# A change to a kernel

A Trainium2 kernel in raw Bass. Each change is traced through the code before it is run; then its result is given, and at the end why.

## The inputs

From the reference program:

~~~python
D_MODEL = 1024
BATCH = 1
SEQ = 1024
DEPTH = 1
DEC_BATCH = 8
DEC_SEQ = 4
PAST_LEN = 1024
PAGE_SIZE = 128
HEAD_DIM = 64
CONV_CH = D_MODEL // 4
CONV_WIDTH = 31
RWKV_HEADS = (3 * D_MODEL // 8) // HEAD_DIM
RWKV_DIM = RWKV_HEADS * HEAD_DIM
ATT_HEADS = (D_MODEL - CONV_CH - RWKV_DIM) // HEAD_DIM
ATT_DIM = ATT_HEADS * HEAD_DIM
MIX_DIM = CONV_CH + RWKV_DIM + ATT_DIM
DECAY_LORA = 64
AAA_LORA = 64
GATE_LORA = 128
CONV_COLS = 2 * CONV_CH
RWKV_COLS = 3 * RWKV_DIM + DECAY_LORA + AAA_LORA + GATE_LORA
ATT_COLS = 3 * ATT_DIM
IN_COLS = CONV_COLS + RWKV_COLS + ATT_COLS
ATT_BLOCK = 128
ATT_BIAS_INIT = -8.0
PEER_HEADS = 8
PEER_DK = 256
N_KEYS = 128
N_EXPERTS = N_KEYS * N_KEYS
PEER_TOPK = 16
PEER_BLOCK = 128
RMS_EPS = 1e-5
LN_EPS = 1e-5
GN_EPS = 64e-5
kernel_name = 'hymba_conv_rwkv7_stickbreak_peer_step'
~~~

The reference program's inputs, by name, type and shape:

~~~text
x_prompt: float32 [1, 1024, 1024]
x_sample: float32 [8, 4, 1024]
cache_k: float32 [1, 80, 128, 6, 64]
cache_v: float32 [1, 80, 128, 6, 64]
state_conv: float32 [1, 8, 30, 256]
state_shift: float32 [1, 8, 1408]
state_wkv: float32 [1, 8, 6, 64, 64]
page_table: int32 [8, 8]
norm1_g: float32 [1, 1024]
w_in: float32 [1, 1024, 3072]
conv_w: float32 [1, 31, 256]
conv_b: float32 [1, 256]
conv_ln_g: float32 [1, 256]
conv_ln_b: float32 [1, 256]
rwkv_mu: float32 [1, 1408]
rwkv_w0: float32 [1, 384]
rwkv_w_up: float32 [1, 64, 384]
rwkv_a0: float32 [1, 384]
rwkv_a_up: float32 [1, 64, 384]
rwkv_g_up: float32 [1, 128, 384]
rwkv_k_k: float32 [1, 384]
rwkv_k_a: float32 [1, 384]
rwkv_r_k: float32 [1, 6, 64]
rwkv_ln_g: float32 [1, 384]
rwkv_ln_b: float32 [1, 384]
att_bias: float32 [1, 6]
w_out: float32 [1, 1024, 1024]
norm2_g: float32 [1, 1024]
peer_w_query: float32 [1, 1024, 2048]
peer_sub_keys: float32 [1, 8, 2, 128, 128]
peer_u: float32 [1, 16384, 1024]
peer_v: float32 [1, 16384, 1024]
final_g: float32 [1024]
~~~

## The kernel

This version passes the check below. Parts that the changes do not touch are left out, as marked.

~~~python
import math
from contextlib import ExitStack
import numpy as np
import concourse.bass as bass
from concourse import mybir
F32 = mybir.dt.float32
U32 = mybir.dt.uint32
ALU = mybir.AluOpType
ACT = mybir.ActivationFunctionType
AX = mybir.AxisListType
P = 128
D = 1024
DC = D // P
SEQ = 1024
DB, DS = 8, 4
NS = DB * DS
T = SEQ + NS
NBLK = -(-T // P)
TP = NBLK * P
HD = 64
# ... lines 21 to 31 left out
CH = 64
NCH = SEQ // CH
SW = DS + 1
SC = SEQ + CH
PW = SC + 1
PAGE = 128
NPG = 1024 // PAGE
POOLN = 80
KEYS = 128
PH = 8
TOPK = 16
# ... lines 43 to 46 left out
class Steps:
    def __init__(self, sem, names):
        self.sem, self.names, self.next = sem, list(names), 0
    def did(self, ins, name):
        assert self.names[self.next % len(self.names)] == name, (self.names[self.next % len(self.names)], name)
        self.next += 1
        ins.then_inc(self.sem, 1)
    def at(self, name, turn=0):
        return turn * len(self.names) + self.names.index(name) + 1
class Chain:
    def __init__(self, eng, sem, base=0):
        self.eng, self.sem, self.base, self.n = eng, sem, base, 0
    def __call__(self, ins):
        self.n += 1
        ins.then_inc(self.sem, 1)
        self.eng.wait_ge(self.sem, self.base + self.n)
def project(nc, io, sb):
    with ExitStack() as ctx:
# ... lines 65 to 73 left out
        sem = lambda name: ctx.enter_context(nc.semaphore(name))
# ... lines 75 to 105 left out
        def _(act):
# ... lines 107 to 116 left out
            def keep(i, dest, off, turn):
                for s in range(3):
                    act.wait_ge(tile_done, 3 * turn + s + 1)
                    nc.scalar.activation(dest[:, bass.ds(3 * i + s, 1), off:off + 512], banks[2 * s][:, :],
                                         ACT.Copy).then_inc(act_free, 1)
# ... lines 122 to 125 left out
            for b in range(NBLK):
                n = min(P, T - b * P)
                act.wait_ge(v_done, b + 1)
                nc.scalar.activation(sb.vtok[0:n, b, :], banks[b % 6][0:n, 0:ATT], ACT.Copy).then_inc(v_kept, 1)
        @block.vector
        def _(dve):
            link = Chain(dve, dve_chain)
            nc.vector.memset(mean_of[:, :], 1.0 / D).then_inc(ones_set, 1)
# ... lines 134 to 195 left out
def attend_prompt(nc, io, sb):
# ... lines 197 to 199 left out
    R = 4
    with ExitStack() as ctx:
        t = lambda name, shape: ctx.enter_context(nc.sbuf_tensor(name, shape, F32))
        sem = lambda name: ctx.enter_context(nc.semaphore(name))
        HIST = KW - 1
        xp, xs = t("conv_rows", [P, CT, HIST + SEQ]), t("conv_rows_sample", [P, CT, DB, HIST + DS])
        gate, scaled = t("conv_gate", [P, SC]), t("conv_scaled", [P, 2, T])
# ... lines 207 to 215 left out
        ps = lambda name: ctx.enter_context(nc.psum_tensor(name, [P, QW], F32))
        Z = [[ps(f"z{h}{n}") for n in range(2)] for h in range(2)]
        A = [ps(f"later{h}") for h in range(2)]
        O = ps("att_out")
# ... lines 220 to 263 left out
        def _(pool):
            nc.gpsimd.memset(xp[:, :, 0:HIST], 0.0).then_inc(padded, 1)
            sample = lambda tile: tile[:, SEQ:SEQ + DB * SW].rearrange("p (b s) -> p b s", s=SW)[:, :, 1:SW]
            for c in range(CT):
                pool.wait_ge(sig_done, c + 1)
                nc.gpsimd.tensor_tensor(xp[:, c, HIST:], sb.prc[:, c, 1:1 + SEQ], gate[:, 0:SEQ], ALU.mult).then_inc(glu_done, 1)
                nc.gpsimd.tensor_tensor(xs[:, c, :, HIST:], sample(sb.prc[:, c, 1:PW]), sample(gate), ALU.mult).then_inc(glu_done, 1)
# ... lines 271 to 275 left out
            for to, rows, _ in tap(c, 0):
                nc.gpsimd.tensor_scalar(to, rows, cw[:, c, 0:1], aff[:, c, 0:1], ALU.mult, ALU.add).then_inc(taps, 1)
            for j in range(1, KW):
# ... lines 279 to 284 left out
                for to, _, product in tap(c, j):
                    nc.gpsimd.tensor_tensor(to, to, product, ALU.add).then_inc(taps, 1)
        @block.vector
        def _(dve):
            def logit(i, n):
# ... lines 290 to 293 left out
                nc.vector.tensor_scalar(zb[:, n % R, cols(n)[0]], Z[h][n // 2 % 2][:, cols(n)[0]], HD ** -0.5, bias2[:, h:h + 1],
                                        ALU.mult, ALU.add).then_inc(logit_done, 1)
# ... lines 296 to 303 left out
            def soft(i, n):
# ... lines 305 to 307 left out
                ins = nc.vector.tensor_tensor(w[:, n % R, on], w[:, n % R, on], zb[:, n % R, on], ALU.max)
                if kt * P // QW == qc:
                    masks[0] += 1
                    ins.then_inc(masked, 1)
                    dve.wait_ge(masked, i * NM + masks[0])
                    ins = nc.vector.tensor_tensor(w[:, n % R, part], w[:, n % R, part], seen[:, :], ALU.mult)
                ins.then_inc(soft_done, 1)
            def diff(i, n):
# ... lines 316 to 320 left out
                ins = nc.vector.tensor_tensor(a[:, n % R, on], zb[:, n % R, on], A[h][:, on], ALU.subtract)
                if kt * P // QW == qc:
                    masks[0] += 1
                    ins.then_inc(masked, 1)
                    dve.wait_ge(masked, i * NM + masks[0])
                    ins = nc.vector.tensor_tensor(a[:, n % R, part], a[:, n % R, part], cap[:, :], ALU.min)
                ins.then_inc(diff_done, 1)
            PAIR_TAPS = (KW - 1) // PA
            def convolve(i, m):
                j = i * PAIR_TAPS + (m + 1)
                dve.wait_ge(taps_dve, 2 * j)
                for to, rows, _ in tap(0, j):
                    nc.vector.scalar_tensor_tensor(to, rows, cw[:, 0, bass.ds(j, 1)], to, ALU.mult, ALU.add).then_inc(taps_dve, 1)
# ... lines 334 to 338 left out
            for to, rows, _ in tap(0, 0):
                nc.vector.tensor_scalar(to, rows, cw[:, 0, 0:1], aff[:, 0, 0:1], ALU.mult, ALU.add).then_inc(taps_dve, 1)
            with dve.Fori(0, PA) as i:
                nc.vector.tensor_copy(q[:, :], sb.qk[:, bass.ds(i, 1), 0:SEQ]).then_inc(q_staged, 1)
                nc.vector.tensor_copy(k[:, :], sb.qk[:, bass.ds(i + PA, 1), 0:SEQ]).then_inc(q_staged, 1)
                nc.vector.tensor_copy(bias2[:, :], bias[:, bass.ds(2 * i, 2)]).then_inc(q_staged, 1)
# ... lines 345 to 358 left out
        def _(act):
            for c in range(CT):
                if c:
                    act.wait_ge(glu_done, 2 * c)
                nc.scalar.activation(gate[:, :], sb.prc[:, CT + c, 1:PW], ACT.Sigmoid).then_inc(sig_done, 1)
            nc.scalar.preload_act_table_set("natural_log_exp_and_others")
            with act.Fori(0, PA) as i:
                nc.scalar.activation(v[:, :, :], sb.vtok[:, 0:SEQ // P, bass.ds(i * P, P)], ACT.Copy).then_inc(v_staged, 1)
                for n in range(-2, U):
# ... lines 368 to 376 left out
                    for qc in range(QCS):
                        if n == min(last_of[qc] + 2, U - 1):
                            act.wait_ge(pv_done, i * U + last_of[qc] + 1)
                            nc.scalar.activation(sb.mix[:, bass.ds(i + DC - PA, 1), qc * QW:(qc + 1) * QW], O[:, :],
                                                 ACT.Copy).then_inc(out_kept, 1)
        @block.tensor
        def _(pe):
            def score(i, n):
                qc, kt, h = units[n]
                if n >= 4:
                    pe.wait_ge(logit_done, i * U + n - 4 + 1)
                on = cols(n)[0]
                nc.tensor.matmul(Z[h][n // 2 % 2][:, on], k[h * HD:(h + 1) * HD, kt * P:(kt + 1) * P],
                                 q[h * HD:(h + 1) * HD, qc * QW + on.start:(qc + 1) * QW], start=True, stop=True).then_inc(z_done, 1)
            def later(i, n):
# ... lines 392 to 395 left out
                for on, new in parts(n):
                    ins = nc.tensor.matmul(A[h][:, on], tri[:, :], w[:, n % R, on], start=new, stop=True, skip_group_check=True)
                ins.then_inc(sum_done, 1)
            def value(i, n):
# ... lines 400 to 407 left out
                for on, new in parts(n):
                    ins = nc.tensor.matmul(O[h * HD:(h + 1) * HD, on], v[:, kt, h * HD:(h + 1) * HD], a[:, n % R, on],
                                           start=new, stop=kt == 0, skip_group_check=True)
                ins.then_inc(pv_done, 1)
# ... lines 412 to 422 left out
def norm_convolution(nc, io, sb):
    with ExitStack() as ctx:
        t = lambda name, shape: ctx.enter_context(nc.sbuf_tensor(name, shape, F32))
        sem = lambda name: ctx.enter_context(nc.semaphore(name))
# ... lines 427 to 441 left out
        def _(act):
# ... lines 443 to 450 left out
            for c in range(CT):
                act.wait_ge(normed, c + 1)
                nc.scalar.activation(sq[:, c, :], y[:, c, 0:T], ACT.Sigmoid, bias=aff[:, c, 2:3],
                                     scale=aff[:, c, 1:2]).then_inc(silu_done, 1)
        @block.vector
        def _(dve):
# ... lines 457 to 471 left out
            for c in range(CT):
                dve.wait_ge(silu_done, c + 1)
                nc.vector.tensor_scalar(y[:, c, 0:T], y[:, c, 0:T], aff[:, c, 1:2], aff[:, c, 2:3],
                                        ALU.mult, ALU.add).then_inc(mixed, 1)
# ... lines 476 to 491 left out
def prepare_rwkv(nc, io, sb):
    with ExitStack() as ctx:
        t = lambda name, shape: ctx.enter_context(nc.sbuf_tensor(name, shape, F32))
        sem = lambda name: ctx.enter_context(nc.semaphore(name))
# ... lines 496 to 501 left out
        lw, aa, cs, before, sq, pw = (t(n, [P, SC]) for n in ("log_decay", "aaa", "log_product", "log_before", "k_sq", "product"))
# ... lines 503 to 507 left out
        V = Steps(sem("rw_dve"), ["scale", "scan", "before", "kraw", "root", "recip", "kk", "am", "knew", "b", "bon", "bonv",
# ... lines 509 to 547 left out
                V.did(nc.vector.tensor_scalar(lw[:, :], lw[:, :], -math.exp(-0.5), None, ALU.mult), "scale")
# ... lines 549 to 551 left out
                V.did(nc.vector.tensor_tensor(before[:, :], cs[:, :], lw[:, :], ALU.subtract), "before")
# ... lines 553 to 624 left out
def scan_rwkv(nc, io, sb):
    with ExitStack() as ctx:
        t = lambda name, shape: ctx.enter_context(nc.sbuf_tensor(name, shape, F32))
        sem = lambda name: ctx.enter_context(nc.semaphore(name))
# ... lines 629 to 632 left out
        eye = t("eye", [P, HD])
# ... lines 634 to 648 left out
        TURNS = NCH // 2
# ... lines 650 to 668 left out
        def last_turn(eng, sets_, name, c, sample):
            s = prompt_sets[sets_]
            eng.wait_ge(s.sem, s.at(name, TURNS - 1 if sample else c - 1))
        chunk_of = lambda c, s, sample: NCH if sample else 2 * c + s
        @block.sync
        def _(sp):
            sp.dma_start(eye[:, :], io["eye2"]).then_inc(const_in, 16)
# ... lines 676 to 679 left out
            sp.wait_ge(V.sem, V.at("state1", TURNS - 1))
# ... lines 681 to 737 left out
        def _(dve):
            def turn(c, V, A, G, E, slots, first, sample):
# ... lines 740 to 769 left out
                if sample:
                    for i in range(PR):
# ... lines 772 to 775 left out
                        nc.vector.tensor_reduce(w0[:, i, :], spread[:, :, :].rearrange("p b v -> p v b"), AX.X, ALU.add).then_inc(AB, 1)
                        dve.wait_ge(AB, 2 * i + 2)
                    at(E, "w0")
                    nc.vector.tensor_tensor(w0[:, :, :], w0[:, :, :], pv(0), ALU.add).then_inc(AB, 1)
                    at(A, "nu0")
                    at(A, "vk0")
                    for i in range(PR):
# ... lines 783 to 788 left out
                        nc.vector.tensor_tensor(s0[:, i, :, :], s0[:, i, :, :], B[(6, 7, 5)[i]][:, :].rearrange("p (b v) -> p b v", v=HD),
                                                ALU.add).then_inc(S2, 1)
# ... lines 791 to 818 left out
                def at(st, name):
                    pe.wait_ge(st.sem, st.at(name, c))
                    pe.sem_inc(sb.passed, 1)
# ... lines 822 to 924 left out
def finish_rwkv(nc, io, sb):
    with ExitStack() as ctx:
        t = lambda name, shape: ctx.enter_context(nc.sbuf_tensor(name, shape, F32))
        sem = lambda name: ctx.enter_context(nc.semaphore(name))
# ... lines 929 to 937 left out
        A = Steps(sem("gn_act"), ["gate", "sq", "root"])
        E = Steps(sem("gn_pe"), ["mean", "gate", "var"])
# ... lines 940 to 968 left out
        def _(act):
            nc.scalar.activation(sb.prc[:, GA, 1:PW], sb.prc[:, GA, 1:PW], ACT.Sigmoid).then_inc(sig, 1)
            for i in range(PR):
                if i:
                    act.wait_ge(V.sem, V.at("gated", i - 1))
                act.wait_ge(E.sem, E.at("gate", i))
# ... lines 975 to 1003 left out
def attend_sample(nc, io, sb):
    NK = NPG + 1
    HQ = AH * DS
    with ExitStack() as ctx:
        t = lambda name, shape, dt=F32: ctx.enter_context(nc.sbuf_tensor(name, shape, dt))
        sem = lambda name: ctx.enter_context(nc.semaphore(name))
        kp, vp = t("k_pages", [P, 2, NPG, ATT]), t("v_pages", [P, 2, NPG, ATT])
        pages, row, k_rows, v_rows = t("pages", [P, DB * NPG], mybir.dt.int32), t("row", [P, 1]), t("s_k_rows", [P, 2, NPG], U32), t("s_v_rows", [P, 2, NPG], U32)
# ... lines 1012 to 1020 left out
        k_in, v_in = [sem(f"s_k_in{n}") for n in range(2)], [sem(f"s_v_in{n}") for n in range(2)]
# ... lines 1022 to 1047 left out
        def _(pool):
            def gather(dst, table, rows, s, arrive):
                pool.sem_inc(sb.passed, 1)
                for g in range(NPG):
                    pool.indirect_dma_start(out=dst[:, s, g, :], out_offset=None, in_=io[table],
                                            in_offset=bass.IndirectOffsetOnAxis(ap=rows[:, s, g:g + 1], axis=0)).then_inc(arrive[s], 16)
# ... lines 1054 to 1070 left out
        def _(dve):
# ... lines 1072 to 1075 left out
            def page_rows(rows, b, s, done):
                nc.vector.tensor_scalar(rows[:, s, :], pages[:, bass.ds(b * NPG, NPG)], float(PAGE), row[:, 0:1],
                                        ALU.mult, ALU.add).then_inc(done, 1)
# ... lines 1079 to 1095 left out
            def body(b, half, s):
# ... lines 1097 to 1100 left out
                if has_next(b, 1):
                    if not first(b):
                        dve.wait_ge(v_in[1 - s], 16 * NPG * (half + s))
# ... lines 1104 to 1138 left out
        def _(act):
            nc.scalar.preload_act_table_set("natural_log_exp_and_others")
            def keep(b):
                for g in range(1, NPG, 2):
                    act.wait_ge(turned, b * NPG + g + 1)
                    nc.scalar.activation(kt[:, g % 3, :], turn[g % 3][:, 0:ATT], ACT.Copy).then_inc(kept[1], 1)
# ... lines 1145 to 1163 left out
        def _(pe):
# ... lines 1165 to 1186 left out
            def body(b, half, s):
# ... lines 1188 to 1193 left out
                pe.wait_ge(v_in[s], 16 * NPG * (half + 1))
# ... lines 1195 to 1203 left out
def close_mixer(nc, io, sb):
    with ExitStack() as ctx:
        t = lambda name, shape: ctx.enter_context(nc.sbuf_tensor(name, shape, F32))
        sem = lambda name: ctx.enter_context(nc.semaphore(name))
        wo, x, h2, h2t = t("w_out", [P, DC, D]), t("x_rows", [P, 2, D]), t("h2_rows", [P, 2, D]), t("h2_turned", [P, 2, DC, P])
        g2, junk, ident = t("g2", [P, D]), t("close_junk", [P, D]), t("close_ident", [P, P])
        ssq, rstd = t("ssq", [P, 2]), t("close_rstd", [P, 2])
        Y = [[ctx.enter_context(nc.psum_tensor(f"close_y{s}{n}", [P, 512], F32)) for n in range(2)] for s in range(2)]
# ... lines 1212 to 1215 left out
        V = Steps(sem("cl_dve"), ["x0", "x1", "recip", "h2"])
# ... lines 1217 to 1220 left out
        def _(sp):
# ... lines 1222 to 1225 left out
            for b in range(NBLK + 1):
# ... lines 1227 to 1231 left out
                if b:
                    s = (b - 1) % 2
                    sp.wait_ge(V.sem, V.at("h2", b - 1))
                    sp.dma_start(io["x1"][b - 1], x[:, s, :]).then_inc(x_out[s], 16)
                    sp.dma_start(io["h2"][b - 1], h2[:, s, :]).then_inc(x_out[s], 16)
# ... lines 1237 to 1256 left out
                V.did(nc.vector.scalar_tensor_tensor(h2[:, s, :], x[:, s, :], rstd[:, s:s + 1], g2[:, :], ALU.mult, ALU.mult), "h2")
        @block.scalar
        def _(act):
            for b in range(NBLK):
                s = b % 2
                act.wait_ge(V.sem, V.at("x1", b))
                A.did(nc.scalar.activation(junk[:, :], x[:, s, :], ACT.Square, accum_out=ssq[:, s:s + 1]), "ssq")
                act.wait_ge(A.sem, A.at("ssq", b))
                A.did(nc.scalar.activation(rstd[:, s:s + 1], ssq[:, s:s + 1], ACT.Sqrt, bias=sb.eps[:, 0:1], scale=1.0 / D), "root")
                act.wait_ge(ET.sem, ET.at("turn", b))
                for n in range(2):
                    A.did(nc.scalar.activation(h2t[:, s, 4 * n:4 * n + 4, :], TR[s][n][:, :], ACT.Copy), f"t{n}")
        @block.tensor
        def _(pe):
            pe.wait_ge(const_in, 16 * (DC + 2))
            pe.wait_ge(pad_set, P // NS - 1)
            def turn(b):
                s = b % 2
                pe.wait_ge(V.sem, V.at("h2", b))
# ... lines 1276 to 1278 left out
                for c in range(DC):
                    last = nc.tensor.transpose(TR[s][c // 4][:, c % 4 * P:(c % 4 + 1) * P], h2[:, s, c * P:(c + 1) * P], ident[:, :])
                ET.did(last, "turn")
            for b in range(NBLK):
# ... lines 1283 to 1285 left out
                for n in range(2):
                    for c in range(DC):
                        last = nc.tensor.matmul(Y[s][n][:, :], sb.mix[:, c, b * P:(b + 1) * P], wo[:, c, n * 512:(n + 1) * 512],
                                                start=c == 0, stop=c == DC - 1)
                E.did(last, "y")
                if b:
# ... lines 1292 to 1299 stand in the diff
    TURNS = NBLK * PH
    GR = P // NS
    last = lambda b: b == NBLK - 1
# ... lines 1303 to 1316 stand in the diff
        sc, work = t_("scores", [P, 2, 2, KEYS]), t_("scores_left", [P, KEYS])
        best, where, wheref = t_("best", [P, 2, TOPK]), t_("where", [P, 2, TOPK], U32), t_("where_f", [P, 2, TOPK])
        cand, left = t_("cand", [P, TOPK, TOPK]), t_("cand_left", [P, TOPK * TOPK])
        top, pos = t_("top", [P, TOPK]), t_("pos", [P, TOPK], U32)
        part, partf = t_("pos_part", [P, 2, TOPK], U32), t_("pos_part_f", [P, 2, TOPK])
# ... lines 1322 to 1329 stand in the diff
        Y = [[ps(f"peer_y{s}{n}") for n in range(2)] for s in range(2)]
        S = [ps(f"peer_s{n}") for n in range(2)]
# ... lines 1332 to 1339 stand in the diff
        summed, y_ready, y_out = sem("p_summed"), sem("y_ready"), sem("y_out")
        C = Steps(sem("choice"), [n + str(side) for side in range(2) for n in ("max_a", "at_a", "left", "max_b", "at_b")]
                  + ["where_f", "cand", "top_a", "neg", "pos_a", "cand_left", "top_b", "pos_b", "first", "second", "parts_f"]
                  + [n + str(side) for side in range(2) for n in ("same", "marked", "pick")] + ["expert"])
        G = Steps(sem("gates"), ["recip", "gate"])
        F = Steps(sem("final_act"), ["ssq", "root"])
        R = Steps(sem("final_dve"), ["recip"])
        def parts_of(b):
            if last(b):
                return [(slice(g * NS, (g + 1) * NS), slice(g, TOPK, GR), slice(0, TOPK // GR)) for g in range(GR)]
            return [(slice(0, P), slice(0, TOPK), slice(0, TOPK))]
# ... lines 1351 to 1358 stand in the diff
            for g in range(2 * PH // WQ):
                if g >= 2:
                    sp.wait_ge(wk_done, 2 * WQ * (g - 1))
                sp.dma_start(wq[g % 2], io["w_query"][g * WQ:(g + 1) * WQ].rearrange("h p n -> p h n")).then_inc(wq_in[g % 2], 16)
            sp.dma_start(h2t[:, 0, :, :], io["h2t"][0]).then_inc(h2t_in[0], 16)
# ... lines 1364 to 1367 left out
            sp.dma_start(h2[:, 0, :], io["h2"][0]).then_inc(h2_in[0], 16)
            sp.dma_start(x1[:, 0, :], io["x1"][0]).then_inc(x1_in[0], 16)
            for b in range(NBLK):
                o = 1 - b % 2
                if not last(b):
                    if b:
                        sp.wait_ge(score_done, PH * b)
                    sp.dma_start(h2t[:, o, :, :], io["h2t"][b + 1]).then_inc(h2t_in[o], 16)
                    if b:
                        sp.wait_ge(dotted, after(PH * b - 1))
                    sp.dma_start(h2[:, o, :], io["h2"][b + 1]).then_inc(h2_in[o], 16)
# ... lines 1379 to 1381 left out
                    sp.wait_ge(y_out, 16 * b)
                if not last(b):
                    sp.dma_start(x1[:, o, :], io["x1"][b + 1]).then_inc(x1_in[o], 16)
            sp.wait_ge(y_ready, NBLK)
            sp.dma_start(io["y"][NBLK - 1, 0:NS, :], x1[0:NS, 0, :]).then_inc(y_out, 16)
# ... lines 1387 to 1402 stand in the diff
                b, h = divmod(t, PH)
                s = b % 2
                def step(name, ins):
                    C.did(ins, name)
                    dve.wait_ge(C.sem, C.at(name, t))
                lo, hi = slice(0, 8), slice(8, TOPK)
                grid = [P, TOPK, TOPK]
                flat = pair(cand[:, :, :])
                if piece == 0:
                    dve.wait_ge(score_kept, t + 1)
                if piece < 2:
                    side = piece
                    x, n = sc[:, t % 2, side, :], str(side)
                    step("max_a" + n, nc.vector.max(best[:, side, lo], x))
                    step("at_a" + n, nc.vector.max_index(where[:, side, lo], best[:, side, lo], x))
                    step("left" + n, nc.vector.match_replace(work[:, :], best[:, side, lo], x, LOW))
                    step("max_b" + n, nc.vector.max(best[:, side, hi], work[:, :]))
                    step("at_b" + n, nc.vector.max_index(where[:, side, hi], best[:, side, hi], work[:, :]))
                if piece == 2:
                    step("where_f", nc.vector.tensor_copy(wheref[:, :, :], where[:, :, :]))
                    step("cand", nc.vector.tensor_tensor(cand[:, :, :], best[:, 0, :].unsqueeze(2).to_broadcast(grid),
                                                         best[:, 1, :].unsqueeze(1).to_broadcast(grid), ALU.add))
                    step("top_a", nc.vector.max(top[:, lo], flat))
                    step("neg", nc.vector.tensor_scalar(neg[:, :], top[:, 0:1], -1.0, None, ALU.mult))
                    step("pos_a", nc.vector.max_index(pos[:, lo], top[:, lo], flat))
                    step("cand_left", nc.vector.match_replace(left[:, :], top[:, lo], flat, LOW))
                    step("top_b", nc.vector.max(top[:, hi], left[:, :]))
                    step("pos_b", nc.vector.max_index(pos[:, hi], top[:, hi], left[:, :]))
                if piece == 3:
                    step("first", nc.vector.tensor_scalar(part[:, 0, :], pos[:, :], int(math.log2(TOPK)), None, ALU.logical_shift_right))
                    step("second", nc.vector.tensor_scalar(part[:, 1, :], pos[:, :], TOPK - 1, None, ALU.bitwise_and))
                    step("parts_f", nc.vector.tensor_copy(partf[:, :, :], part[:, :, :]))
                    for side in range(2):
                        n = str(side)
                        step("same" + n, nc.vector.tensor_tensor(same[:, :, :], partf[:, side, :].unsqueeze(2).to_broadcast(grid),
                                                                 iota[:, :].unsqueeze(1).to_broadcast(grid), ALU.is_equal))
                        step("marked" + n, nc.vector.tensor_tensor(same[:, :, :], same[:, :, :],
                                                                   wheref[:, side, :].unsqueeze(1).to_broadcast(grid), ALU.mult))
                        step("pick" + n, nc.vector.tensor_reduce(pick[:, side, :], same[:, :, :], AX.X, ALU.add))
                    for r, mine, kept in parts_of(b):
                        ins = nc.vector.scalar_tensor_tensor(expert[r, s, h, kept], pick[r, 0, mine], float(KEYS), pick[r, 1, mine],
                                                             ALU.mult, ALU.add)
                    step("expert", ins)
            def gates(t):
                b, h = divmod(t, PH)
                dve.wait_ge(exps_done, t + 1)
                G.did(nc.vector.reciprocal(esum[:, :], esum[:, :]), "recip")
                dve.wait_ge(G.sem, G.at("recip", t))
# ... lines 1451 to 1468 stand in the diff
                                                  Y[s][k][0:n, :], ALU.add)
                ins.then_inc(summed, 1)
            def normalise(b):
                s, n = b % 2, rows_of(b)
                dve.wait_ge(F.sem, F.at("root", b))
                R.did(nc.vector.reciprocal(rstd[0:n, :], rstd[0:n, :]), "recip")
                dve.wait_ge(R.sem, R.at("recip", b))
                nc.vector.scalar_tensor_tensor(x1[0:n, s, :], x1[0:n, s, :], rstd[0:n, 0:1], gf[0:n, :], ALU.mult, ALU.mult)\
                    .then_inc(y_ready, 1)
            nc.vector.memset(sb.eps[:, 0:1], RMS_EPS).then_inc(eps_set, 1)
            dve.wait_ge(const_in, 64)
            for t in range(LEAD):
                for piece in range(4):
                    choose(t, piece)
                if t == 0:
                    gates(0)
            for t in range(TURNS):
# ... lines 1486 to 1513 stand in the diff
        def _(act):
            def keep(t):
                act.wait_ge(score_done, t + 1)
                if t >= 2:
                    act.wait_ge(C.sem, C.at("at_b1", t - 2))
                nc.scalar.activation(sc[:, t % 2, :, :], S[t % 2][:, 0:HN], ACT.Copy).then_inc(score_kept, 1)
            def exps(t):
                act.wait_ge(C.sem, C.at("top_b", t))
                nc.scalar.activation(expo[:, :], top[:, :], ACT.Exp, bias=neg[:, 0:1], accum_out=esum[:, 0:1]).then_inc(exps_done, 1)
            def norm(b):
                s, n = b % 2, rows_of(b)
                act.wait_ge(summed, b + 1)
                F.did(nc.scalar.activation(norm_junk[0:n, :], x1[0:n, s, :], ACT.Square, accum_out=ssq[0:n, 0:1]), "ssq")
                act.wait_ge(F.sem, F.at("ssq", b))
                F.did(nc.scalar.activation(rstd[0:n, :], ssq[0:n, 0:1], ACT.Sqrt, bias=sb.eps[0:n, 0:1], scale=1.0 / D), "root")
            for hc in range(2 * PH):
                for j in range(2):
                    act.wait_ge(wk_done, 2 * hc + j + 1)
                    nc.scalar.activation(wk[:, 4 * j:4 * j + 4, hc * P:(hc + 1) * P], WK[(2 * hc + j) % 4][:, :], ACT.Copy).then_inc(wk_kept, 1)
            act.wait_ge(const_in, 64)
            act.wait_ge(eps_set, 1)
            keep(0)
            keep(1)
# ... lines 1537 to 1561 stand in the diff
                    norm(b - 1)
            norm(NBLK - 1)
        @block.tensor
        def _(pe):
            def score(t):
                b, h = divmod(t, PH)
                if h == 0:
                    pe.wait_ge(h2t_in[b % 2], 16 * (b // 2 + 1))
                if t >= 2:
                    pe.wait_ge(score_kept, t - 1)
                for c in range(DC):
                    ins = nc.tensor.matmul(S[t % 2][:, 0:HN], h2t[:, b % 2, c, :], wk[:, c, h * HN:(h + 1) * HN], start=c == 0, stop=c == DC - 1)
                ins.then_inc(score_done, 1)
            pe.wait_ge(key_in, 16)
            for hc in range(2 * PH):
                g = hc // WQ
                pe.wait_ge(wq_in[g % 2], 16 * (g // 2 + 1))
                for j in range(2):
                    if hc >= 2:
                        pe.wait_ge(wk_kept, 2 * hc + j - 3)
                    for c in range(4):
                        ins = nc.tensor.matmul(WK[(2 * hc + j) % 4][:, c * P:(c + 1) * P], wq[g % 2][:, hc % WQ, (4 * j + c) * P:(4 * j + c + 1) * P],
                                               keys[:, hc, :], start=True, stop=True)
                    ins.then_inc(wk_done, 1)
            pe.wait_ge(wk_kept, 4 * PH)
            for t in range(LEAD + 1):
                score(t)
            for t in range(TURNS):
                b, h = divmod(t, PH)
# ... lines 1591 to 1605 stand in the diff
def build(nc, io):
    with ExitStack() as ctx:
        sb = Resident()
        sb.passed = ctx.enter_context(nc.semaphore("passed"))
        sb.mix = ctx.enter_context(nc.sbuf_tensor("mix", [P, DC, TP], F32))
        sb.eps = ctx.enter_context(nc.sbuf_tensor("eps", [P, 4], F32))
# ... lines 1612 to 1632 left out
def layout(given):
    dense = np.ascontiguousarray
    f4 = np.float32
    a = lambda name: np.asarray(given[name])
    chans = lambda arr, n: arr.reshape(n, P)
    everywhere = lambda arr: dense(np.broadcast_to(arr, (P,) + arr.shape))
    x = np.concatenate([a("x_prompt").reshape(SEQ, D), a("x_sample").reshape(NS, D)], 0)
# ... lines 1640 to 1642 left out
    out = {
# ... lines 1644 to 1652 left out
        "ident": np.eye(P, dtype=f4), "ident_groups": np.tile(np.eye(NS, dtype=f4), (P // NS, 1)),
# ... lines 1654 to 1671 left out
    out.update({
        "conv_w": dense(a("conv_w")[0].T.reshape(CT, P, KW).transpose(1, 0, 2)),
        "conv_affine": dense(np.stack([conv("conv_b"), conv("conv_ln_g"), conv("conv_ln_b")], -1).transpose(1, 0, 2)),
# ... lines 1675 to 1677 left out
    keep = np.ones(SC, f4)
# ... lines 1679 to 1682 left out
    s, t = np.arange(CH)[:, None], np.arange(CH)[None, :]
# ... lines 1684 to 1687 left out
    sample = [(s < t) & same, (s <= t) & same, (s < t) & same, np.zeros_like(same), (s > t) & same]
    masks = np.stack([np.stack(prompt), np.stack(sample)]).astype(f4)
    masks = np.tile(masks.transpose(2, 0, 1, 3), (2, 1, 1, 1))
    step = np.arange(CH)
    of_seq = ((step[:, None] // SW == np.arange(DB)[None, :]) & real(step)[:, None]).astype(f4)
    out.update({
        "rwkv_mu": dense(chans(a("rwkv_mu")[0], RT).T),
        "wa_up": dense(np.concatenate([a("rwkv_w_up")[0], a("rwkv_a_up")[0]], 0)),
        "g_up": dense(a("rwkv_g_up")[0]),
        "rwkv_par": dense(np.stack(par, -1).transpose(1, 0, 2)),
        "head_sum": (part[:, None] // HD == part[None, :] // HD).astype(f4),
        "scan_keep": everywhere(keep),
        "eye2": np.tile(np.eye(CH, dtype=f4), (2, 1)),
        "chunk_masks": dense(np.repeat(masks[:, :, :, None, :], PR, axis=3)),
        "seq_mask": dense(np.repeat(np.tile(of_seq, (2, 1))[:, :, None], HD, axis=2)),
        "state_shift": dense(a("state_shift")[0].T.reshape(RT, P, DB).transpose(1, 0, 2)),
        "state_wkv": dense(a("state_wkv")[0].transpose(1, 3, 0, 2).reshape(PR, P, DB, HD).transpose(1, 0, 2, 3)),
    })
    out.update({
# ... lines 1707 to 1713 stand in the diff
    "y": (NBLK, P, D), "k_new": (P, PA, T), "v_new": (T, ATT),
    "conv_new_prompt": (P, CT, KW - 1), "conv_new_sample": (CT, P, DB, KW - 1), "shift_new": (P, RT, 1 + DB),
    "wkv_new_prompt": (P, PR, HD), "wkv_new_sample": (P, PR, DB, HD),
}
SCRATCH = {"x1": (NBLK, P, D), "h2": (NBLK, P, D), "h2t": (NBLK, P, DC, P)}
def kernel(**inputs):
# ... lines 1720 to 1722 left out
    arrays, io = {}, {}
    for name, arr in layout(inputs).items():
        arrays["in_" + name] = np.ascontiguousarray(arr)
        io[name] = nc.dram_tensor("in_" + name, arr.shape, mybir.dt.from_np(arr.dtype), kind="ExternalInput").ap()
    for name, shape in OUTPUTS.items():
        io[name] = nc.dram_tensor("out_" + name, shape, F32, kind="ExternalOutput").ap()
    for name, shape in SCRATCH.items():
        io[name] = nc.dram_tensor("scratch_" + name, shape, F32).ap()
    build(nc, io)
    got = run_bass_kernel_spmd(nc, [arrays], core_ids=[0]).results[0]
    out = lambda name: np.asarray(got["out_" + name])
    y = out("y").reshape(TP, D)
# ... lines 1735 to 1743 left out
    return (y[:SEQ].reshape(1, SEQ, D), y[SEQ:T].reshape(DB, DS, D),
            prompt(k), prompt(v), conv_p, shift[:, :1], wkv_p,
            sample(k), sample(v), conv_s, shift[:, 1:], wkv_s)
~~~

## The check

Each version is built for the chip and then run in the instruction-level simulator with its race detector on. The run must end, and the outputs must be finite and agree with the reference within bounds. A version can fail by a data race, a semaphore race, a deadlock, NaN or inf, wrong values, a read of memory that it has not written, or a refusal by the build. The simulator fills memory that was never written with NaN and refuses most reads of bytes that still belong to an earlier tile.

## Change 1, to the kernel above

~~~diff
--- before.py
+++ after.py
@@ -1292,8 +1292,7 @@
                     turn(b - 1)
             turn(NBLK - 1)
 def peer(nc, io, sb):
-    RING = 12
-    GP = 4
+    RING = 8
     HN = 2 * KEYS
     LOW = -3.0e38
     LEAD = 2
@@ -1303,14 +1302,12 @@
     rows_of = lambda b: NS if last(b) else P
     picks_of = lambda b: TOPK // GR if last(b) else TOPK
     at_pick = lambda t, k: (t // PH) * PH * TOPK + (t % PH) * picks_of(t // PH) + k
-    at_group = lambda t, q: at_pick(t, 0) // GP + q
-    groups_of = lambda t: picks_of(t // PH) // GP
     after = lambda t: at_pick(t, picks_of(t // PH))
     with ExitStack() as ctx:
         t_ = lambda name, shape, dt=F32: ctx.enter_context(nc.sbuf_tensor(name, shape, dt))
         sem = lambda name: ctx.enter_context(nc.semaphore(name))
         wk = t_("wk", [P, DC, PH * HN])
-        uv = t_("uv_rows", [P, RING, 2 * D])
+        u, v = t_("u_rows", [P, RING, D]), t_("v_rows", [P, RING, D])
         h2, h2t, x1 = t_("p_h2", [P, 2, D]), t_("p_h2t", [P, 2, DC, P]), t_("p_x1", [P, 2, D])
         gf, ident, iota = t_("final_g", [P, D]), t_("p_ident", [P, P]), t_("iota", [P, TOPK])
         ident4 = t_("ident_groups", [P, NS])
@@ -1322,8 +1319,8 @@
         same, pick = t_("same", [P, TOPK, TOPK]), t_("pick", [P, 2, TOPK])
         expert, gate = t_("expert", [P, 2, PH, TOPK], U32), t_("p_gate", [P, 2, PH, TOPK])
         neg, expo, esum = t_("neg_max", [P, 1]), t_("exp_top", [P, TOPK]), t_("exp_sum", [P, 1])
-        hid, gel, wgt = t_("hidden", [P, 2, GP]), t_("gelu", [P, 2, GP]), t_("weights", [P, 2, GP])
-        diag = t_("diag", [P, 2 * GP, P])
+        hid, gel, wgt = t_("hidden", [P, 2, TOPK]), t_("gelu", [P, 2, TOPK]), t_("weights", [P, 2, TOPK])
+        diag = t_("diag", [P, RING, P])
         norm_junk = t_("norm_junk", [P, D])
         ssq, rstd = t_("p_ssq", [P, 4]), t_("p_rstd", [P, 1])
         ps = lambda name: ctx.enter_context(nc.psum_tensor(name, [P, 512], F32))
@@ -1332,8 +1329,8 @@
         WK = [ps(f"peer_k{n}") for n in range(2)] + Y[1]
         const_in, key_in, wq_in = sem("p_const"), sem("p_key_in"), [sem(f"p_wq_in{n}") for n in range(2)]
         wk_done, wk_kept, eps_set = sem("wk_done"), sem("wk_kept"), sem("p_eps_set")
-        uv_in = [sem(f"uv_in{n}") for n in range(RING)]
-        dotted, uv_free = sem("dotted"), sem("uv_free")
+        u_in, v_in = [sem(f"u_in{n}") for n in range(RING)], [sem(f"v_in{n}") for n in range(RING)]
+        dotted, v_free = sem("dotted"), sem("v_free")
         h2_in, h2t_in, x1_in = ([sem(f"{n}_{s}") for s in range(2)] for n in ("p_h2_in", "p_h2t_in", "p_x1_in"))
         gelu_done, weights_done, diag_done = sem("gelu_done"), sem("weights_done"), sem("diag_done")
         score_done, score_kept, exps_done = sem("score_done"), sem("score_kept"), sem("exps_done")
@@ -1351,8 +1348,8 @@
         pair = lambda ap: ap.rearrange("p a n -> p (a n)")
         block = ctx.enter_context(nc.Block())
         WQ = 4
-        wq = [uv[:, n * WQ // 2:(n + 1) * WQ // 2, :].rearrange("p s (h d) -> p (s h) d", h=2) for n in range(2)]
-        keys = uv[:, WQ, :].rearrange("p (h n) -> p h n", n=KEYS)
+        wq = [u[:, n * WQ:(n + 1) * WQ, :] for n in range(2)]
+        keys = pair(v[:, 0:2, :]).rearrange("p (h n) -> p h n", n=KEYS)
         @block.sync
         def _(sp):
             sp.dma_start(keys, io["sub_keys"]).then_inc(key_in, 16)
@@ -1387,16 +1384,30 @@
             sp.wait_ge(y_out, 16 * NBLK)
         @block.gpsimd
         def _(pool):
-            for t in range(TURNS):
+            def fetch_u(t, k):
                 b, h = divmod(t, PH)
-                pool.wait_ge(C.sem, C.at("expert", t))
-                for k in range(picks_of(b)):
-                    m = at_pick(t, k)
-                    if m >= RING:
-                        pool.wait_ge(uv_free, m - RING + 1)
-                    pool.indirect_dma_start(out=uv[:, m % RING, :], out_offset=None, in_=io["peer_uv"],
-                                            in_offset=bass.IndirectOffsetOnAxis(ap=expert[:, b % 2, h, k:k + 1], axis=0))\
-                        .then_inc(uv_in[m % RING], 16)
+                m = at_pick(t, k)
+                if m >= RING:
+                    pool.wait_ge(dotted, m - RING + 1)
+                pool.indirect_dma_start(out=u[:, m % RING, :], out_offset=None, in_=io["peer_u"],
+                                        in_offset=bass.IndirectOffsetOnAxis(ap=expert[:, b % 2, h, k:k + 1], axis=0))\
+                    .then_inc(u_in[m % RING], 16)
+            def fetch_v(t, k):
+                b, h = divmod(t, PH)
+                m = at_pick(t, k)
+                if m >= RING:
+                    pool.wait_ge(v_free, m - RING + 1)
+                pool.indirect_dma_start(out=v[:, m % RING, :], out_offset=None, in_=io["peer_v"],
+                                        in_offset=bass.IndirectOffsetOnAxis(ap=expert[:, b % 2, h, k:k + 1], axis=0))\
+                    .then_inc(v_in[m % RING], 16)
+            for t in range(TURNS + 1):
+                if t < TURNS:
+                    pool.wait_ge(C.sem, C.at("expert", t))
+                for k in range(TOPK):
+                    if t < TURNS and k < picks_of(t // PH):
+                        fetch_u(t, k)
+                    if t and k < picks_of((t - 1) // PH):
+                        fetch_v(t - 1, k)
         @block.vector
         def _(dve):
             def choose(t, piece):
@@ -1451,18 +1462,18 @@
                 for r, mine, kept in parts_of(b):
                     ins = nc.vector.tensor_scalar(gate[r, b % 2, h, kept], expo[r, mine], esum[r, 0:1], None, ALU.mult)
                 G.did(ins, "gate")
-            def weigh(t, q):
+            def weigh(t):
                 b, h = divmod(t, PH)
-                g = at_group(t, q)
-                dve.wait_ge(gelu_done, g + 1)
+                K = picks_of(b)
+                dve.wait_ge(gelu_done, t + 1)
                 dve.wait_ge(G.sem, G.at("gate", t))
-                if g >= 2:
-                    dve.wait_ge(diag_done, GP * (g - 1))
-                nc.vector.tensor_tensor(wgt[:, g % 2, :], gel[:, g % 2, :], gate[:, b % 2, h, q * GP:(q + 1) * GP], ALU.mult)\
+                if t >= 2:
+                    dve.wait_ge(diag_done, after(t - 2))
+                nc.vector.tensor_tensor(wgt[:, t % 2, 0:K], gel[:, t % 2, 0:K], gate[:, b % 2, h, 0:K], ALU.mult)\
                     .then_inc(weights_done, 1)
             def add_values(b):
                 s, n = b % 2, rows_of(b)
-                dve.wait_ge(uv_free, after(PH * b + PH - 1))
+                dve.wait_ge(v_free, after(PH * b + PH - 1))
                 dve.wait_ge(x1_in[s], 16 * (b // 2 + 1))
                 for k in range(2):
                     ins = nc.vector.tensor_tensor(x1[0:n, s, k * 512:(k + 1) * 512], x1[0:n, s, k * 512:(k + 1) * 512],
@@ -1486,28 +1497,26 @@
                 b, h = divmod(t, PH)
                 if h == 0:
                     dve.wait_ge(h2_in[b % 2], 16 * (b // 2 + 1))
-                for q in range(groups_of(t)):
-                    g = at_group(t, q)
-                    for k in range(GP):
-                        m = g * GP + k
-                        if k == 0 and g >= 2:
-                            dve.wait_ge(gelu_done, g - 1)
-                        dve.wait_ge(uv_in[m % RING], 16 * (m // RING + 1))
-                        nc.vector.tensor_tensor_reduce(out=uv[:, m % RING, 0:D], in0=uv[:, m % RING, 0:D], in1=h2[:, b % 2, :],
-                                                       scale=1.0, scalar=0.0, op0=ALU.mult, op1=ALU.add,
-                                                       accum_out=hid[:, g % 2, k:k + 1]).then_inc(dotted, 1)
-                        if k == 0 and g:
-                            weigh(*((t, q - 1) if q else (t - 1, groups_of(t - 1) - 1)))
-                    if q == 0 and t + 1 < TURNS:
+                for k in range(picks_of(b)):
+                    m = at_pick(t, k)
+                    if k == 0 and t >= 2:
+                        dve.wait_ge(gelu_done, t - 1)
+                    dve.wait_ge(u_in[m % RING], 16 * (m // RING + 1))
+                    nc.vector.tensor_tensor_reduce(out=u[:, m % RING, :], in0=u[:, m % RING, :], in1=h2[:, b % 2, :],
+                                                   scale=1.0, scalar=0.0, op0=ALU.mult, op1=ALU.add,
+                                                   accum_out=hid[:, t % 2, k:k + 1]).then_inc(dotted, 1)
+                    if k == 0 and t:
+                        weigh(t - 1)
+                    if k == 0 and t + 1 < TURNS:
                         gates(t + 1)
-                    if t + LEAD < TURNS:
-                        for piece in range(4 * q // groups_of(t), 4 * (q + 1) // groups_of(t)):
-                            choose(t + LEAD, piece)
-                    if b and h == 0 and q == groups_of(t) - 1:
-                        add_values(b - 1)
-                    if b and h == 2 and q == groups_of(t) - 1:
-                        normalise(b - 1)
-            weigh(TURNS - 1, groups_of(TURNS - 1) - 1)
+                    quarter = picks_of(b) // 4
+                    if t + LEAD < TURNS and k % quarter == quarter - 1:
+                        choose(t + LEAD, k // quarter)
+                if b and h == 1:
+                    add_values(b - 1)
+                if b and h == 3:
+                    normalise(b - 1)
+            weigh(TURNS - 1)
             add_values(NBLK - 1)
             normalise(NBLK - 1)
         @block.scalar
@@ -1537,25 +1546,25 @@
             exps(0)
             exps(1)
             keep(2)
+            exps(2)
             for t in range(TURNS):
                 b, h = divmod(t, PH)
                 eye = ident4 if last(b) else ident
                 n = rows_of(b)
-                for q in range(groups_of(t)):
-                    g = at_group(t, q)
-                    act.wait_ge(dotted, GP * (g + 1))
-                    if g >= 2:
-                        act.wait_ge(weights_done, g - 1)
-                    nc.scalar.activation(gel[:, g % 2, :], hid[:, g % 2, :], ACT.Gelu_apprx_tanh).then_inc(gelu_done, 1)
-                    if q == groups_of(t) - 1 and t + LEAD < TURNS:
-                        exps(t + LEAD)
-                    act.wait_ge(weights_done, g + 1)
-                    for k in range(GP):
-                        m = g * GP + k
-                        if m >= 2 * GP:
-                            act.wait_ge(uv_free, m - 2 * GP + 1)
-                        nc.scalar.activation(diag[:, m % (2 * GP), 0:n], eye[:, 0:n], ACT.Copy, scale=wgt[:, g % 2, k:k + 1])\
-                            .then_inc(diag_done, 1)
+                K = picks_of(b)
+                act.wait_ge(dotted, after(t))
+                if t >= 2:
+                    act.wait_ge(weights_done, t - 1)
+                nc.scalar.activation(gel[:, t % 2, 0:K], hid[:, t % 2, 0:K], ACT.Gelu_apprx_tanh).then_inc(gelu_done, 1)
+                act.wait_ge(weights_done, t + 1)
+                for k in range(K):
+                    m = at_pick(t, k)
+                    if m >= RING:
+                        act.wait_ge(v_free, m - RING + 1)
+                    nc.scalar.activation(diag[:, m % RING, 0:n], eye[:, 0:n], ACT.Copy, scale=wgt[:, t % 2, k:k + 1])\
+                        .then_inc(diag_done, 1)
+                if t + LEAD + 1 < TURNS:
+                    exps(t + LEAD + 1)
                 if t + LEAD + 1 < TURNS:
                     keep(t + LEAD + 1)
                 if b and h == 1:
@@ -1591,15 +1600,15 @@
                 s, n = b % 2, rows_of(b)
                 if h == 0 and b >= 2:
                     pe.wait_ge(summed, b - 1)
-                for q in range(groups_of(t)):
-                    for k in range(GP):
-                        m = at_group(t, q) * GP + k
-                        pe.wait_ge(diag_done, m + 1)
-                        for j in range(2):
-                            ins = nc.tensor.matmul(Y[s][j][0:n, :], diag[:, m % (2 * GP), 0:n], uv[:, m % RING, D + j * 512:D + (j + 1) * 512],
-                                                   start=h == 0 and q == 0 and k == 0, stop=h == PH - 1 and m + 1 == after(t))
-                        ins.then_inc(uv_free, 1)
-                    if q == (1 if groups_of(t) > 1 else 0) and t + LEAD + 1 < TURNS:
+                for k in range(picks_of(b)):
+                    m = at_pick(t, k)
+                    pe.wait_ge(diag_done, m + 1)
+                    pe.wait_ge(v_in[m % RING], 16 * (m // RING + 1))
+                    for j in range(2):
+                        ins = nc.tensor.matmul(Y[s][j][0:n, :], diag[:, m % RING, 0:n], v[:, m % RING, j * 512:(j + 1) * 512],
+                                               start=h == 0 and k == 0, stop=h == PH - 1 and m + 1 == after(t))
+                    ins.then_inc(v_free, 1)
+                    if k == picks_of(b) // 2 - 1 and t + LEAD + 1 < TURNS:
                         score(t + LEAD + 1)
 class Resident:
     pass
@@ -1707,7 +1716,7 @@
         "sub_keys": dense(a("peer_sub_keys")[0].transpose(3, 0, 1, 2).reshape(P, 2 * PH, KEYS)),
         "w_query": dense(a("peer_w_query")[0].T.reshape(2 * PH, P, D)),
         "iota": everywhere(np.arange(TOPK, dtype=f4)),
-        "peer_uv": np.concatenate([a("peer_u")[0], a("peer_v")[0]], 1),
+        "peer_u": a("peer_u")[0], "peer_v": a("peer_v")[0],
     })
     return out
 OUTPUTS = {
~~~

### Trace

**Step 1. The diff, hunk by hunk.**
- Constants: `RING` goes from 12 to 8. `GP`, `at_group` and `groups_of` disappear.
- Buffers: `uv` `[P, 12, 2048]` becomes `u` and `v`, each `[P, 8, 1024]`. `hid`, `gel` and `wgt` grow to 16 columns per slot. `diag` has `RING` slots.
- Semaphores: `uv_in` splits into `u_in` and `v_in`, eight each. `uv_free` becomes `v_free`.
- Startup aliases: `wq` lies on `u`, `keys` on `v[:, 0:2]`.
- Pool: `fetch_u(t, k)` is interleaved with `fetch_v(t - 1, k)`, over `TURNS + 1` trips.
- Vector: `weigh` runs once per turn. The dot loop runs per pick, `choose` per quarter, and `add_values` and `normalise` move to the ends of turns with h 1 and 3.
- Scalar: `exps(2)` is added before the loop. GELU runs per turn, and `exps(t + LEAD + 1)` comes after the diagonals and before `keep(t + LEAD + 1)`.
- Tensor: a wait on `v_in` is added, the rhs is `v`, and `score` runs at the middle pick.
- Host: `peer_u` and `peer_v` replace `peer_uv`.

**Step 2. Sizes and indices.** T = 1056, so NBLK = 9 and TURNS = 72. The last block has 32 rows, GR = 4 and 4 picks. Pick numbers run 0..1023 for blocks 0..7 and 1024..1055 for block 8. Ring bytes per partition fall from 12 * 8192 = 98304 to 2 * 8 * 4096 = 65536. `diag` had 2 * 4 = 8 slots and still has 8. The three small arrays grow by 3 * 2 * 12 * 4 = 288 bytes. Space shrinks overall.

**Step 3. Do the startup aliases fit?** `wq[0]` is `u[:, 0:4, :]` and `wq[1]` is `u[:, 4:8, :]`, each `[P, 4, 1024]`, which matches `wq[g % 2][:, hc % WQ, ...]`. `keys` holds 2 * 1024 = 2048 = 16 * 128 elements. Both fit and do not overlap. Could a gather overwrite them early? The first gather waits for `expert` of turn 0. That needs `score_kept`, hence `score(0)`, which follows `pe.wait_ge(wk_kept, 4 * PH)`: all 32 key-fold outputs were evacuated by then. Closed.

**Step 4. Can increments on `u_in` or `v_in` mix?** The Trainium skill's DMA page warns that two DMAs in flight on one semaphore can meet a wait between them. Slot 0 receives m = 0 and then m = 8. `fetch_u` for m = 8 waits `dotted >= 1`, and dot 0 came after `u_in[0] >= 16`. `fetch_v` for m = 8 waits `v_free >= 1`, and that matmul came after `v_in[0] >= 16`. One is in flight per slot, so this closes.

**Step 5. Double slots of `hid`, `gel`, `wgt`.** Dot (2, 0) overwrites `hid` slot 0 after `gelu_done >= 1`. GELU 2 overwrites `gel` slot 0 after `weights_done >= 1`. `weigh(2)` overwrites `wgt` slot 0 after `diag_done >= after(0)` = 16. All three follow the last reader.

**Step 6. `exps(2)` before the loop.** It rewrites `expo` and `esum`. Does it need a score not yet kept? It waits for `top_b` of choice 2, produced in vector turn 0 at k = 11. `choose(2, 0)` at k = 3 waits `score_kept >= 3`, given by `keep(0)`, `keep(1)` and `keep(2)`, all ahead of `exps(2)` on the scalar queue. `score(2)` is in the tensor prologue, `range(LEAD + 1)`. `gates(1)` at k = 0 needs `exps_done >= 2`, from `exps(0)` and `exps(1)`, and it reads `expo` before `top_b` of choice 2 in the vector queue. This one proceeds.

**Step 7. Turn 0 on pool, vector and scalar.** Pool issues u 0..7, then u 8 after `dotted >= 1`, and so on to u 15. Vector does 16 dots and all four pieces of choice 2. Scalar finishes `exps(2)`, then waits `dotted >= 16`, runs GELU 0, and waits `weights_done >= 1`.

Vector turn 1, k = 0: u 16 is issued because `dotted >= 9` holds. The dot completes, `weigh(0)` raises `weights_done` to 1, and `gates(2)` needs `exps_done >= 3`, met by `exps(2)`.

**Step 8. Scalar after the diagonals of turn 0.** Diagonals 8..15 need `v_free` 1..8. Pool interleaves v 0..7 with u 16..23. The latest of those, u 23, needs `dotted >= 16`, which holds. Tensor therefore consumes v 0..7 and all 16 diagonals are made. At k = 7 tensor issues `score(3)`; its wait `score_kept >= 2` holds, so `score_done` reaches 4.

The next scalar call is `exps(3)`, then `keep(3)`, by the order of the added and context lines:
`if t + LEAD + 1 < TURNS: exps(t + LEAD + 1)`
`if t + LEAD + 1 < TURNS: keep(t + LEAD + 1)`.

**Step 9. Can `exps(3)` start?** It holds `act.wait_ge(C.sem, C.at("top_b", 3))`. Choice 3 is made in vector turn 1, because the call is `choose(t + LEAD, k // quarter)`. Piece 0, at k = 3, begins with `dve.wait_ge(score_kept, t + 1)`, here `score_kept >= 4`.

`score_kept` is incremented only in `keep`. Calls before the loop are `keep(0)`, `keep(1)` and `keep(2)`, so it stands at 3. The fourth increment is `keep(3)`, behind `exps(3)` on the scalar queue. The cycle is: scalar `exps(3)` waits for vector `top_b` of choice 3; vector `choose(3, 0)` waits for scalar `keep(3)`; `keep(3)` stands behind `exps(3)`.

**Step 10. Does another path break the cycle?** Could choice 3 have been made earlier? The vector prologue is `for t in range(LEAD)`, choices 0 and 1; turn 0 makes choice 2. No. Could the C count reach the value from other steps? `Steps.did` counts strictly in name order, and `top_b` of turn 3 lies beyond every step of turn 2. No. In the version before, the scalar called `exps(t + LEAD)` followed by `keep(t + LEAD + 1)`, so the score for the exponentials had been kept one turn earlier. The extra turn of lead in `exps` removed that gap.

**Step 11. State at the stop.** Vector halts at turn 1, k = 3, with `dotted` = 20. Pool issues u 27 (needs 20) and v 11, then stops at u 28 (needs 21). Tensor consumes v 0..11 and waits on v 12. Scalar stands at `exps(3)`. No engine can move.

**Step 12. Remaining places.** `add_values(b - 1)` at the end of the h 1 turn waits for all values of the previous block; pool fetches the last turn's values of that block during the h 0 turn, so it adds no cycle. `fetch_v(t - 1)` reads an `expert` slot rewritten only two blocks later. The last trip, t = 72, fetches the four v rows of turn 71. The tensor operand `v[:, m % RING, j * 512:(j + 1) * 512]` is 512 fp32 wide, one PSUM bank. Nothing here fails before turn 1.

**Step 13. Weighing.** The circular wait between `exps(3)` and `choose(3, 0)` does not depend on timing, and it is reached in the second turn of the expert phase. No race, build limit or unwritten read was found ahead of it. The forecast is a hang.

Verdict before the run: it deadlocks (chance of passing: 2 in 100).

### Result

The version deadlocked.

~~~text
DeadlockException: Deadlock detected!
simulate(): machine quiescent with 20 timeline(s) still parked — deadlock:
  Core 0: DVE waits for ACT, ACT waits for DVE.
  The program has branches, so an instruction said to be still to come may never run.
  Core 0: DVE is stuck at I-15453 (Max, kernel.py:1427): score_kept (Sem246) is 3 and must be >= 4. ACT I-22326 (Activation, kernel.py:1528) would add 1, but
~~~

## Trying a fix

Step 9 found this cycle. DVE's `Max` is piece 0 of choice 3, parked with `score_kept` at 3 and needing 4; ACT's would-be increment is `keep(3)`, behind `exps(3)`. The repair must run `keep` first while retaining the longer lead of `exps`. The message is cut after ACT.

~~~diff
--- before.py
+++ after.py
@@ -1565,7 +1565,7 @@
                         .then_inc(diag_done, 1)
                 if t + LEAD + 1 < TURNS:
+                    keep(t + LEAD + 1)
+                if t + LEAD + 1 < TURNS:
                     exps(t + LEAD + 1)
-                if t + LEAD + 1 < TURNS:
-                    keep(t + LEAD + 1)
                 if b and h == 1:
                     norm(b - 1)
~~~

After the diagonals of turn 0, `keep(3)` needs only `score(3)` and choice 1, both available. Vector turn 1 then makes choice 3 without another scalar result, so `exps(3)` follows; the pattern repeats each turn. `gates(t + 1)` still precedes the choice whose `exps` overwrites `expo` and `esum`. The patch adds no space and changes no count. The remaining risk is a fault the early stop hid, perhaps in the 32-row block or the left-out lines. Chance of passing: 88 in 100.

The patched version passed the check.

The run confirms the cure: with `keep(3)` ahead of `exps(3)`, every turn ended without a deadlock or race report, values agreed, and no hidden second fault appeared, though the patched version was not run on a chip. The swap adds no wait. The extra turn of lead in `exps` and the split rings remain, so no part of the change is given up. No other printed place needs the same mending. The printed message does not end at ACT's name: it runs on to `would add 1, but` and is cut there, so that ACT was parked at `exps(3)` comes from step 9.

## Why change 1 failed

On an in-order queue, a call may wait only for a result that needs nothing issued behind it. The scalar queue had broken this rule.

Before the change, `exps(t + LEAD)` used a score kept one turn earlier, and that gap protected the order of the two calls.

A chip would be harmed too. The Trainium skill's PSUM page states that the ScalarE and VectorE queues are strict FIFO, and its hang guide lists an unsatisfiable set of semaphore waits as a cause of hangs.

The trace in hindsight. The forecast of a hang was right. Steps 9 and 10 decided it and hold: one finds the cycle, the other rules out an earlier choice 3.

Recounted, step 11 holds: `dotted` is 16 + 4 = 20, u 27 needs 20 and u 28 needs 21, though the message does not print those values. The cycle does not rest on left-out lines.

The first run stopped in turn 1, so for the later turns it left unsettled the race checks of steps 4 and 5 and the remarks of step 12. The patched version keeps those rings and places and passed, which supports them for the whole run.

To carry over. When a change moves one call in an in-order engine's loop a turn ahead, check whether its wait depends, through another engine, on an increment that the same queue issues only after it; count the semaphore at the first trip.
